# A change to a kernel

A Trainium2 kernel in Tile. Each change is traced through the code before it is run; then its result is given, and at the end why.

## The inputs

From the reference program:

~~~python
D_MODEL = 2048
BATCH = 1
SEQ = 256
DEPTH = 1
GRID_W = 64
CTX_LEN = 256
HEAD_DIM = 128
N_Q_HEADS = 16
N_KV_HEADS = 4
Q_PER_KV = N_Q_HEADS // N_KV_HEADS
WINDOW = 128
BLOCK = 128
ROPE_THETA = 10000.0
GLA_HEADS = 4
GLA_DK = D_MODEL // 2 // GLA_HEADS
GLA_DV = D_MODEL // GLA_HEADS
GLA_LOWRANK = 16
GLA_GATE_NORM = 16.0
GLA_CHUNK = 64
D_FF = 5632
CONV_W = 3
EPS = 1e-6
ATTN_WIDTH = N_Q_HEADS * HEAD_DIM
KV_WIDTH = N_KV_HEADS * HEAD_DIM
GLA_K_WIDTH = GLA_HEADS * GLA_DK
GLA_V_WIDTH = GLA_HEADS * GLA_DV
IN_SPLITS = (ATTN_WIDTH, KV_WIDTH, KV_WIDTH, GLA_K_WIDTH, GLA_K_WIDTH, GLA_V_WIDTH, GLA_V_WIDTH,
             GLA_LOWRANK, GLA_LOWRANK, D_MODEL, D_MODEL)
IN_WIDTH = sum(IN_SPLITS)
kernel_name = "hybrid_swa_gla_convffn_prefix_dit"
_drawn_inputs = setup_inputs
def setup_inputs(seed: int = 0) -> dict:
    key = jax.random.key(seed)
    ks = jax.random.split(key, 24)
    D, L = D_MODEL, DEPTH
    def nrm(k, shape, s):
        return jax.random.normal(k, shape, jnp.float32) * s
    return {
        "x": nrm(ks[0], (BATCH, SEQ, D), 1.0),
        "c": nrm(ks[1], (BATCH, D), 1.0),
        "ctx": nrm(ks[2], (BATCH, CTX_LEN, D), 1.0),
        "c_ctx": nrm(ks[3], (D,), 1.0),
        "w_mod": nrm(ks[4], (L, D, 6 * D), 0.5 * D ** -0.5),
        "b_mod": nrm(ks[5], (L, 6 * D), 0.02),
        "g_mix": 1.0 + nrm(ks[6], (L, D), 0.05),
        "w_in": nrm(ks[7], (L, D, IN_WIDTH), D ** -0.5),
        "q_norm": 1.0 + nrm(ks[8], (L, HEAD_DIM), 0.05),
        "k_norm": 1.0 + nrm(ks[9], (L, HEAD_DIM), 0.05),
        "attn_sink": nrm(ks[10], (L, N_Q_HEADS), 0.5),
        "w_gate_f": nrm(ks[11], (L, GLA_LOWRANK, GLA_K_WIDTH), GLA_LOWRANK ** -0.5),
        "b_gate_f": nrm(ks[12], (L, GLA_K_WIDTH), 0.1),
        "w_gate_b": nrm(ks[13], (L, GLA_LOWRANK, GLA_K_WIDTH), GLA_LOWRANK ** -0.5),
        "b_gate_b": nrm(ks[14], (L, GLA_K_WIDTH), 0.1),
        "gla_norm": 1.0 + nrm(ks[15], (L, GLA_DV), 0.05),
        "w_attn_o": nrm(ks[16], (L, ATTN_WIDTH, D), ATTN_WIDTH ** -0.5),
        "w_gla_o": nrm(ks[17], (L, GLA_V_WIDTH, D), GLA_V_WIDTH ** -0.5),
        "w_out": nrm(ks[18], (L, D, D), D ** -0.5),
        "g_ffn": 1.0 + nrm(ks[19], (L, D), 0.05),
        "w_up": nrm(ks[20], (L, D, 2 * D_FF), D ** -0.5),
        "conv_w": nrm(ks[21], (L, CONV_W, 2 * D_FF), CONV_W ** -0.5),
        "conv_b": nrm(ks[22], (L, 2 * D_FF), 0.02),
        "w_down": nrm(ks[23], (L, D_FF, D), D_FF ** -0.5),
    }
def setup_inputs(seed=0):
    import zlib
    import numpy as np
    out = dict(_drawn_inputs(seed))
    spreads = {}
    factors = {'b_mod': 2.771,
     'g_mix': 4.929,
     'q_norm': 8.0,
     'k_norm': 8.0,
     'attn_sink': 8.0,
     'w_gate_f': 3.885,
     'b_gate_f': 8.0,
     'w_gate_b': 4.315,
     'b_gate_b': 8.0,
     'gla_norm': 8.0,
     'g_ffn': 3.663,
     'conv_b': 8.0}
    for name, (base, spread) in spreads.items():
        noise = np.random.default_rng([zlib.crc32(name.encode()), seed]).standard_normal(out[name].shape)
        drawn = base * np.exp(spread * noise) if base else spread * noise
        out[name] = __import__('jax').numpy.asarray(drawn.astype(out[name].dtype))
    for name, factor in factors.items():
        out[name] = (out[name] * factor).astype(out[name].dtype)
    return out
~~~

## The kernel

This version passes the check below. Parts that the changes do not touch are left out, as marked.

~~~python
from contextlib import ExitStack
import numpy as np
import concourse.bass as bass
import concourse.tile as tile
from concourse import mybir
F32 = mybir.dt.float32
F32R = mybir.dt.float32r
U8 = mybir.dt.uint8
AF = mybir.ActivationFunctionType
ALU = mybir.AluOpType
AX = mybir.AxisListType
PSUM = bass.MemoryType.PSUM
P = 128
D = 2048
T = 256
KT = D // P
HD = 128
GRID_W = 64
EPS = 1e-6
NEG = -3.0e38
ORDERED = (mybir.EngineType.PE, mybir.EngineType.DVE, mybir.EngineType.Activation)
QA, KA, VA, QB, KB, VB, RB = 0, 2048, 2560, 3072, 4096, 5120, 7168
LR, GA, GB = 9216, 9248, 11296
LEAD = 4
NCOL = 128 + 4 * 88 + 16
WARM = (0, 8, 4, 3, 8)
MODB = [(t, 1) for t in range(4)] + [(t, 2) for t in range(4, 16, 2)]
DFF = 5632
SCALE = HD ** -0.5
def layer_kernel(ctx, tc, A, out):
    nc = tc.nc
    V, S, G, PE = nc.vector, nc.scalar, nc.gpsimd, nc.tensor
    pool = lambda *a, **k: ctx.enter_context(tc.tile_pool(*a, **k))
    cst = pool(name="cst", bufs=1)
    big = pool(name="big", bufs=16)
    wr = pool(name="wr", bufs=7)
    wh = pool(name="wh", bufs=3)
    f2 = pool(name="f2", bufs=1)
    sm = pool(name="sm", bufs=4)
    dram = pool(name="dram", bufs=1, space=bass.MemoryType.DRAM)
    acc = pool(name="acc", bufs=4, space=PSUM)
    ps = pool(name="ps", bufs=1, space=PSUM)
    w_in = A["w_in"][0]
    w_mod = A["w_mod"][0]
    F2_BUFS = {"fa": 4, "fb": 4, "fc": 6, "mod": 2}
    def M(name, shape, dt=F32):
        return big.tile(shape, dt, name=name, tag="M")
    def W2(tag, name, shape, dt=F32):
        return f2.tile(shape, dt, name=name, tag=tag, bufs=F2_BUFS[tag])
    def bank(name, shape=(P, 512), side=False):
        return ps.tile(list(shape), F32, name=name, tag="side" if side else "main", bufs=3 if side else 1)
    def split(hi, lo, src):
        S.activation(hi, src, AF.Copy)
        V.tensor_tensor(lo, src, hi.bitcast(F32), op=ALU.subtract)
    last, pin = [None], [None]
    def mm(*a, **k):
        last[0] = PE.matmul(*a, **k).ins
    def after(i):
        if pin[0] is not None:
            tc.add_manual_dep(i.ins, pin[0].name, mybir.DependencyInfo(
                mybir.DependencyClass.NoSync, mybir.DependencyReason.DATA), reason="place among the products")
        return i
    def mm_b(*a, **k):
        return after(PE.matmul(*a, **k))
    def turn_b(*a):
        return after(PE.transpose(*a))
    def here():
        return len(nc.cur_bb.bb.instructions)
    def in_order(start):
        before = {}
        for i in nc.cur_bb.bb.instructions[start:]:
            if i.engine in ORDERED:
                if i.engine in before:
                    tc.add_manual_dep(i, before[i.engine].name, mybir.DependencyInfo(
                        mybir.DependencyClass.NoSync, mybir.DependencyReason.DATA), reason="order of the program")
                before[i.engine] = i
    chain = [None]
    def load(dst, src):
        d = nc.sync.dma_start(dst, src).ins
        if chain and chain[-1] is None:
            chain[:] = [d]
        elif chain:
            tc.add_manual_dep(d, chain[-1].name, mybir.DependencyInfo(
                mybir.DependencyClass.NoSync, mybir.DependencyReason.DATA), reason="order of loads")
            chain[:] = [d]
        return d
    S.preload_act_table_set("natural_log_exp_and_others")
    cT = sm.tile([P, KT, 2], F32, name="cT", tag="t128", bufs=2)
    nc.scalar.dma_start(cT, A["k_cT"])
    sel = cst.tile([P, 34], F32, name="sel")
    nc.scalar.dma_start(sel, A["k_sel"])
    cols = cst.tile([P, NCOL], F32, name="cols")
    nc.scalar.dma_start(cols[:, 0:112], A["k_cols"][:, 0:112])
    ident = cst.tile([P, P], F32, name="ident")
    lmask = cst.tile([P, 7, P], U8, name="lmask")
    sink = cst.tile([P, 16], F32, name="sink")
    ones = cst.tile([P, P], F32, name="ones")
    cS = W2("fb", "cS", [P, KT, 32])
    ccol = cst.tile([P, KT], F32, name="ccol")
    bmod, gmix, gffn = cols[:, 0:96], cols[:, 96:112], cols[:, 112:128]
    cw0, cw1, cw2, cb = (cols[:, 128 + 88 * i:216 + 88 * i] for i in range(4))
    nbg = cols[:, 480:496]
    bsc1 = cst.tile([P, KT], F32, name="bsc1")
    bg_steps = []
    bg_rate = [0.0, 0.0]
    beside = []
    later = []
    count = [0]
    def defer(n, fn):
        later.append([n, fn])
    def flush():
        while later:
            later.pop(0)[1]()
    def tick():
        pin[0] = last[0]
        count[0] += 1
        for e in later:
            e[0] -= 1
        due = [e for e in later if e[0] < 0]
        later[:] = [e for e in later if e[0] >= 0]
        for e in due:
            e[1]()
        if beside:
            beside[2] += beside[1]
            while beside[2] >= 1.0:
                beside[2] -= 1.0
                next(beside[0], None)
        pace()
        pin[0] = None
    def pace():
        bg_rate[1] += bg_rate[0]
        while bg_rate[1] >= 1.0 and bg_steps:
            bg_rate[1] -= 1.0
            bg_steps.pop(0)()
    opening = [True]
    def wload(src):
        n = src.shape[0] // P
        raw = wr.tile([P, 2, 512], F32, name="raw", tag="raw")
        load(raw[:, 0:n, :], src.rearrange("(c p) d -> p c d", p=P))
        return raw
    def wsplit(src, raw=None):
        raw = raw or wload(src)
        with tc.high_priority():
            hi = wh.tile([P, 2, 512], F32R, name="whi", tag="whi")
            lo = wh.tile([P, 2, 512], F32R, name="wlo", tag="wlo")
            n = src.shape[0] // P
            split(hi[:, 0:n, :], lo[:, 0:n, :], raw[:, 0:n, :])
        return hi, lo
    def proj_nat(w, r0, c0, kts, lhs, evac, get=wsplit, spare=0, banks=None):
        go = banks is None
        if go:
            banks = [bank("acx", side=True) if i < spare else acc.tile([P, 512], F32, name="acc", tag="acc")
                     for i in range(len(lhs))]
        for k0 in kts[::2]:
            tick()
            nk = min(2, kts[-1] + 1 - k0)
            hi, lo = get(w[r0 + k0 * P:r0 + (k0 + nk) * P, c0:c0 + 512])
            for i, l in enumerate(lhs):
                for k in range(nk):
                    kt = k0 + k
                    ahi, alo = l(kt)
                    mm(banks[i], ahi, hi[:, k, :], start=(go and kt == kts[0]), stop=False)
                    mm(banks[i], alo, hi[:, k, :], start=False, stop=False)
            if opening[0]:
                pace()
            for i, l in enumerate(lhs):
                for k in range(nk):
                    kt = k0 + k
                    mm(banks[i], l(kt)[0], lo[:, k, :], start=False, stop=(evac is not None and kt == kts[-1]))
        if evac is None:
            return banks
        for i in range(len(lhs)):
            evac(i, banks[i])
    def proj_T(w, c0, kts, rhs, evac, get=wsplit, banks=None, spare=(), nf=4):
        n = len(rhs)
        per = 2 // n
        go = banks is None
        if go:
            banks = [bank("acx", side=True) if i in spare else acc.tile([P, 512], F32, name="acc", tag="acc")
                     for i in range(nf // per)]
        for k0 in kts[::2]:
            tick()
            nk = min(2, kts[-1] + 1 - k0)
            hi, lo = get(w[k0 * P:(k0 + nk) * P, c0:c0 + 512])
            for part in range(2):
                if part and opening[0]:
                    pace()
                for f in range(nf):
                    for k in range(nk):
                        kt = k0 + k
                        w_ = (lo if part else hi)[:, k, f * P:(f + 1) * P]
                        for i, r in enumerate(rhs):
                            b = (f % per) if n == 1 else i
                            o = banks[f // per][:, b * T:(b + 1) * T]
                            ahi, alo = r(kt)
                            mm(o, w_, ahi, start=(go and kt == kts[0] and b == 0 and part == 0),
                                      stop=(evac is not None and kt == kts[-1] and part == 1), skip_group_check=True)
                            if part == 0:
                                mm(o, w_, alo, start=False, stop=False, skip_group_check=True)
        if evac is None:
            return banks
        for i in range(len(banks)):
            evac(i, banks[i])
    def proj_pair(w, c0, kts, pair, banks, evac):
        for k0 in kts[::2]:
            tick()
            nk = min(2, kts[-1] + 1 - k0)
            hi, lo = wsplit(w[k0 * P:(k0 + nk) * P, c0:c0 + 512])
            for f in range(4):
                for k in range(nk):
                    mm(banks[f], hi[:, k, f * P:(f + 1) * P], pair(k0 + k),
                              start=(k0 + k == kts[0]), stop=False, skip_group_check=True)
            for f in range(4):
                for k in range(nk):
                    mm(banks[f][:, 0:T], lo[:, k, f * P:(f + 1) * P], pair(k0 + k)[:, 0, :],
                              start=False, stop=(k0 + k == kts[-1]), skip_group_check=True)
        for f in range(4):
            evac(f, banks[f])
    ALL = list(range(KT))
    def mod_both(b):
# ... lines 221 to 225 left out
        def get(i):
            raw = M("mraw", [P, nk, w])
            load(raw, src[i].rearrange("p (k w) -> p k w", k=nk))
            raws.append(raw)
        def step(i):
            if i == 0:
                a.append(bank(f"pm{b}", (P, w), side=True))
            for k in range(nk):
                kt = i * nk + k
                q = 32 * (kt % 4)
                PE.matmul(a[0][q:q + 32, :], cS[:, kt, :], raws[i][:, k, :], start=(kt < 4), stop=(kt >= 12))
            if i == 16 // nk - 1:
                copy()
        def copy():
            tr.append(W2("fb", "mtr", [P, w]))
            S.activation(tr[0], a[0], AF.Copy)
        def fold():
            pc = bank(f"pcol{b}", (P, 2, n, 2))
            for part in range(2):
                for j in range(n):
                    PE.matmul(pc[:, part, j, :], tr[0][:, (part * n + j) * P:(part * n + j + 1) * P], sel[:, 0:2],
                              start=True, stop=True)
            for part, dst, add in ((0, shift1, bmod), (1, scale1, bsc1)):
                V.tensor_tensor(dst[:, :, t0:t0 + n], pc[:, part].rearrange("p n s -> p s n"),
                                add[:, t0:t0 + n].unsqueeze(1).to_broadcast([P, 2, n]), op=ALU.add)
            d = scale1[:, :, t0:t0 + n]
            V.tensor_tensor(d, d, gmix[:, t0:t0 + n].unsqueeze(1).to_broadcast([P, 2, n]), op=ALU.mult)
        n_ = 16 // nk
        return [lambda i=i: get(i) for i in range(n_)], [lambda i=i: step(i) for i in range(n_)] + [fold]
    def matvec(parts, put=lambda fn: defer(3, fn)):
        seq = [(part, j, k0) for part in parts for j in range(part[4]) for k0 in range(0, KT, 2)]
        raws, a = {}, []
        def get(i):
            if i < len(seq) and i not in raws:
                (w, c0, _, _, _, _), j, k0 = seq[i]
                raws[i] = wload(w[k0 * P:k0 * P + 256, c0 + j * 512:c0 + (j + 1) * 512])
        def step(i):
# ... lines 263 to 275 left out
            if k0 == KT - 2:
                tr = W2("mod", "mtr", [P, 16, 32])
                V.transpose(tr.rearrange("p a c -> p (a c)"), a[0])
                rs = sm.tile([P, 16], F32, name="mrs", tag="mrs", bufs=2)
                V.tensor_reduce(rs, tr, op=ALU.add, axis=AX.X)
                def out():
                    pc = bank("pcl", (32, 16))
                    mm_b(pc, sel[:, 0:32], rs, start=True, stop=True)
                    pv = pc.rearrange("p (a b) -> p b a", b=4)
                    d = dst[:, 4 * j:4 * j + 4]
                    for b4 in range(4):
                        V.tensor_copy(d[32 * b4:32 * b4 + 32, :], pv[:, b4, :])
                    if b0 is not None:
                        V.tensor_tensor(d, d, bmod[:, b0 + j * 4:b0 + j * 4 + 4], op=ALU.add)
                put(out)
        return [lambda i=i: step(i) for i in range(len(seq))]
    def rows_from_cols(name, col):
        pt = bank("pt_" + name, (KT, P), side=True)
        turn_b(pt, col, ident)
        row = sm.tile([KT, P], F32, name="row", tag="t128", bufs=2)
        S.activation(row, pt, AF.Copy)
        d = dram.tile([KT, P], F32, name="d" + name)
        G.dma_start(d, row)
        r = M(name, [P, D])
        G.dma_start(r, d.rearrange("k p -> (k p)").partition_broadcast(P))
        return r
    shift1 = cst.tile([P, 2, KT], F32, name="shift1")
    scale1 = cst.tile([P, 2, KT], F32, name="scale1")
    shift2 = cst.tile([P, KT], F32, name="shift2")
    scale2 = cst.tile([P, KT], F32, name="scale2")
    gcol1 = cst.tile([P, KT], F32, name="gcol1")
    gcol2 = cst.tile([P, KT], F32, name="gcol2")
    s2w = cst.tile([P, 4], F32, name="s2w")
    def rms_scale(ss, n, shape):
        v = sm.tile(shape, F32, name="msq", tag="msq")
        r = sm.tile(shape, F32, name="rstd", tag="rstd")
        t = sm.tile(shape, F32, name="newt", tag="newt")
        V.tensor_scalar(v, ss, 1.0 / n, EPS, op0=ALU.mult, op1=ALU.add)
        S.activation(r, v, AF.Ln)
        S.activation(r, r, AF.Exp, scale=-0.5)
        V.tensor_tensor(t, r, r, op=ALU.mult)
        V.tensor_tensor(t, t, v, op=ALU.mult)
        V.tensor_scalar(t, t, -0.5, 1.5, op0=ALU.mult, op1=ALU.add)
        V.tensor_tensor(r, r, t, op=ALU.mult)
        return r
    def token_rows(tag, name, cols):
        pr = bank("pr", (P, T), side=True)
        for t in range(2):
            dg = sm.tile([P, P], F32, name="dg", tag="t128", bufs=2)
            V.tensor_scalar(dg, ident, cols[:, t:t + 1], None, op0=ALU.mult)
            PE.matmul(pr[:, t * P:(t + 1) * P], ones[:, 0:P], dg, start=True, stop=True)
        r = W2(tag, name, [P, T])
        S.activation(r, pr, AF.Copy)
        return r
    groups = MODB
    xr, rrow1 = [], []
    def load_tokens(s):
        for h in range(2):
            xr.append(M(f"xr{s}{h}", [P, 8, T]))
            for q in (0, 4):
                load(xr[-1][:, q:q + 4, :], A["k_cxT" if s else "k_xT"][h, :, q:q + 4, :])
    def token_sum(s, q, to):
        x_ = xr[2 * s + q // 2][:, 4 * (q % 2):4 * (q % 2) + 4, :]
        sq = wr.tile([P, 4, T], F32, name="sq4", tag="raw")
        S.activation(sq, x_, AF.Square)
        V.tensor_tensor(sq[:, 0:2, :], sq[:, 0:2, :], sq[:, 2:4, :], op=ALU.add)
        for k in range(2):
            PE.matmul(to, ones[:, 0:P], sq[:, k, :], start=(q == 0 and k == 0), stop=(q == 3 and k == 1))
        warm(WARM[0])
    cold = []
    def warm(n):
        if not cold:
            cold.append(acc.tile([P, 512], F32, name="warm", tag="acc"))
        for _ in range(n):
            PE.matmul(cold[0][:, 0:P], ones[:, 0:P], ones[:, 0:P], start=True, stop=True)
    def token_factors(s, ps_):
        vt = W2("fb", "vt", [P, 2, T])
        v, t = vt[:, 0, :], vt[:, 1, :]
        r = W2("fa", f"rrow{s}", [P, T])
        V.tensor_scalar(v, ps_, 1.0 / D, EPS, op0=ALU.mult, op1=ALU.add)
        S.activation(r, v, AF.Ln)
        S.activation(r, r, AF.Exp, scale=-0.5)
        yield
        V.tensor_tensor(t, r, r, op=ALU.mult)
        V.tensor_tensor(t, t, v, op=ALU.mult)
        V.tensor_scalar(t, t, -0.5, 1.5, op0=ALU.mult, op1=ALU.add)
        V.tensor_tensor(r, r, t, op=ALU.mult)
        rrow1.append(r)
    def h_tok(s, t):
        return lambda kt: (hh[s][kt // 8][:, kt % 8, t * P:(t + 1) * P],
                           hl[s][kt // 8][:, kt % 8, t * P:(t + 1) * P])
    def h_all(s):
        return lambda kt: (hh[s][kt // 8][:, kt % 8, :], hl[s][kt // 8][:, kt % 8, :])
    h_x = [h_tok(0, 0), h_tok(0, 1)]
    h_xc = h_x + [h_tok(1, 0), h_tok(1, 1)]
    def affine_split(hi, lo, xk, row, scale, shift):
        V.scalar_tensor_tensor(xk, xk, scale, row, op0=ALU.mult, op1=ALU.mult)
        S.activation(hi, xk, AF.Identity, bias=shift)
        V.scalar_tensor_tensor(lo, xk, shift, hi.bitcast(F32), op0=ALU.add, op1=ALU.subtract)
    def affine_group(ss, t0, n):
        los = []
        for kt in range(t0, t0 + n):
            for s in ss:
                if kt % 8 == 0:
                    hh[s].append(M(f"h{s}{kt // 8}hi", [P, 8, T], F32R))
                    hl[s].append(M(f"h{s}{kt // 8}lo", [P, 8, T], F32R))
                xk = xr[2 * s + kt // 8][:, kt % 8, :]
                hi, lo = hh[s][kt // 8][:, kt % 8, :], hl[s][kt // 8][:, kt % 8, :]
                sh = shift1[:, s, kt:kt + 1]
                V.scalar_tensor_tensor(xk, xk, scale1[:, s, kt:kt + 1], rrow1[s], op0=ALU.mult, op1=ALU.mult)
                S.activation(hi, xk, AF.Identity, bias=sh)
                los.append((lo, xk, sh, hi))
        for lo, xk, sh, hi in los:
            V.scalar_tensor_tensor(lo, xk, sh, hi.bitcast(F32), op0=ALU.add, op1=ALU.subtract)
    def add_to(dst, first):
        def evac(i, b):
            if first:
                if i % 2:
                    V.tensor_copy(dst(i), b)
                else:
                    S.activation(dst(i), b, AF.Copy)
            else:
                V.tensor_tensor(dst(i), dst(i), b, op=ALU.add)
        return evac
    hh, hl = [[], []], [[], []]
    mods = [mod_both(b) for b in range(len(MODB))]
    of_group = [[b for b, (t, _) in enumerate(MODB) if t0 <= t < t0 + n] for t0, n in groups]
    def prep(g):
        out = []
        for b in of_group[g]:
            gets, steps = mods[b]
            t, n = MODB[b]
            for i, f in enumerate(steps):
                out.append([gets[i] if i < len(gets) and b > 2 else None, f])
            out.append([None, lambda t=t, n=n: affine_group((0, 1), t, n)])
        gets = [o[0] for o in out if o[0]]
        lead = gets[:LEAD]
        rest = gets[LEAD:]
        todo = [lambda: [f() for f in lead]]
        for o in out:
            todo.append(lambda o=o, f=(rest.pop(0) if o[0] and rest else None): ((f and f()), o[1]()))
        return todo
    qb0 = [W2("fc", "qb0", [P, 512]) for _ in range(4)]
    kbt = M("kb0", [P, 4, 512])
    vb0 = M("vb0", [P, 4, 512])
    C0 = {"Q": QB, "Q0": QB, "Q1": QB + 512, "K": KB, "V": VB}
    runs, chunks = [], []
    for gi, (t0, n) in enumerate(groups):
        run = ["Q", "K", "V"] if n == 1 else ["Q0", "Q1", "K", "V"]
        runs.append(run[::-1] if gi % 2 else run)
        if n == 1:
            chunks.extend([(t0, 0), (t0, 1)][::-1 if gi % 2 else 1])
        else:
            chunks.extend([w_in[t0 * P:t0 * P + 256, C0[b]:C0[b] + 512] for b in runs[-1]])
    loaded, ready = [], []
    def fetch(n=1):
        for _ in range(n):
            if not chunks:
                return
            src = chunks.pop(0)
            if isinstance(src, tuple):
                kt, p = src
                raw = wr.tile([P, 2, 512], F32, name="raw", tag="raw")
                rows = w_in[kt * P:(kt + 1) * P]
                if p == 0:
                    load(raw.rearrange("p a b -> p (a b)"), rows[:, QB:QB + 1024])
                else:
                    load(raw[:, 0, :], rows[:, KB:KB + 512])
                    load(raw[:, 1, :], rows[:, VB:VB + 512])
                loaded.append(raw)
            else:
                loaded.append(wload(src))
    def halve():
        if loaded:
            raw = loaded.pop(0)
            hi = wh.tile([P, 2, 512], F32R, name="whi", tag="whi")
            lo = wh.tile([P, 2, 512], F32R, name="wlo", tag="wlo")
            split(hi, lo, raw)
            ready.append((hi, lo))
    def take(_=None):
        fetch()
        halve()
        return ready.pop(0)
    def take_one():
        pair = []
        def kv(i):
            def get(_):
                if not pair:
                    pair.append(take())
                return tuple(x[:, i:i + 1, :] for x in pair[0])
            return get
        return {"Q": lambda _: tuple(x.rearrange("p (o a) b -> p o (a b)", o=1) for x in take()),
                "K": kv(0), "V": kv(1)}
    opened = here()
    V.memset(ones, 1.0)
    V.memset(cS, 0.0)
    warm(WARM[1])
    ec = sm.tile([P, KT, 2], F32, name="ec", tag="t128", bufs=2)
    S.activation(ec, cT, AF.Exp, scale=-1.0)
    V.tensor_scalar(ec, ec, 1.0, None, op0=ALU.add)
    V.reciprocal(ec, ec)
    V.tensor_tensor(cS[:, :, 0:2], cT, ec, op=ALU.mult)
    load_tokens(0)
    load_tokens(1)
    for f in mods[0][0]:
        f()
    fetch(1)
    load(ident, A["k_ident"])
    load(cols[:, 112:NCOL], A["k_cols"][:, 112:NCOL])
    fetch(1)
    for f in mods[1][0]:
        f()
    fetch(2)
    load(lmask, A["k_lmask"])
    load(sink, A["attn_sink"][0].partition_broadcast(P))
    for f in mods[2][0]:
        f()
    sums = [bank("pss", (P, T), side=True) for _ in range(2)]
    for q in range(4):
        token_sum(0, q, sums[0])
    token_sum(1, 0, sums[1])
    fx = token_factors(0, sums[0])
    next(fx)
    token_sum(1, 1, sums[1])
    for _ in fx:
        pass
    token_sum(1, 2, sums[1])
    token_sum(1, 3, sums[1])
    for _ in token_factors(1, sums[1]):
        pass
    V.tensor_scalar(bsc1, bmod[:, 16:32], 1.0, None, op0=ALU.add)
    warm(WARM[2])
    for f in mods[0][1][:-1]:
        f()
        warm(WARM[3])
    first = loaded.pop(0)
    hi = wh.tile([P, 2, 512], F32R, name="whi", tag="whi")
    lo = wh.tile([P, 2, 512], F32R, name="wlo", tag="wlo")
    S.activation(hi, first, AF.Copy)
    mods[0][1][-1]()
    warm(WARM[4])
    affine_group((0, 1), 0, 1)
    V.tensor_tensor(lo, first, hi.bitcast(F32), op=ALU.subtract)
    ready.append((hi, lo))
    halve()
    def q_out(i0):
        return lambda i: qb0[i0 + i]
    outs = {"Q": q_out(0), "Q0": q_out(0), "Q1": q_out(2),
            "K": lambda i: kbt[:, i, :], "V": lambda i: vb0[:, i, :]}
    held, done = {}, set()
    for gi, (t0, n) in enumerate(groups):
        kts = ALL[t0:t0 + n]
        run = runs[gi]
        more = gi + 1 < len(groups)
        if gi == 0:
            V.tensor_copy(ccol, cS[:, :, 0])
            bg_steps.extend(mods[1][1] + [lambda: affine_group((0, 1), 1, 1)])
            bg_rate[:] = [1.0, -2.0]
        elif more:
            bg_steps.extend(prep(gi + 1))
            bg_rate[:] = [1.5 * len(bg_steps) / (2 * len(run)) + 0.01, 0.0]
        one = take_one()
        for b in run:
            keep = more and (b == "V" if gi % 2 == 0 else b[0] == "Q")
            banks = held.pop(b, None)
            if b == "Q0" and "Q" in held:
                q4 = held.pop("Q")
                banks, held["Q1"] = q4[0:2], q4[2:4]
            evac = None if keep else add_to(outs[b], b[0] not in done)
            get = one[b] if n == 1 else take
            if b == "V":
                r = proj_nat(w_in, 0, VB, kts, h_xc, evac, get, 2, banks)
            elif b == "K":
                r = proj_T(w_in, KB, kts, [h_all(0), h_all(1)], evac, get, banks)
            elif b == "Q":
                r = proj_T(w_in, QB, kts, [h_all(0)], evac, get, banks, (2, 3), 8)
            else:
                r = proj_T(w_in, C0[b], kts, [h_all(0)], evac, get, banks, (0, 1) if b == "Q1" else ())
            if keep:
                held[b] = r
            elif b != "Q0" or "Q1" not in run[run.index(b):]:
                done.add(b[0])
        while bg_steps:
            bg_steps.pop(0)()
    V.tensor_scalar(nbg, nbg, -1.0, None, op0=ALU.mult)
    in_order(opened)
    opening[0] = False
    chain.clear()
    wtm = M("wtm", [P, 1024])
    for j in range(4):
        G.dma_start(wtm[32 * j:32 * j + 16, :], A["w_gate_f"][0])
        G.dma_start(wtm[32 * j + 16:32 * j + 32, :], A["w_gate_b"][0])
    wgl = M("wgl", [P, 2048], F32R)
    wg = wgl[:, 0:1024]
    lr = wgl[:, 1024:2048].rearrange("p (d t) -> p d t", d=2)
    S.activation(wg, wtm, AF.Copy)
    V.tensor_tensor(wg[64:P, :], wtm[64:P, :], wg[64:P, :].bitcast(F32), op=ALU.subtract)
    wlr = W2("fb", "wlr", [P, KT, 32])
    G.dma_start(wlr, A["k_wlr"])
    pl = bank("plr")
    for k4 in range(4):
        for s in range(2):
            for part in (hh, hl):
                for k in range(4):
                    kt = 4 * k4 + k
                    PE.matmul(pl[32 * k:32 * k + 32, s * T:(s + 1) * T], wlr[:, kt, :],
                              part[s][kt // 8][:, kt % 8, :].bitcast(F32),
                              start=(k4 == 0 and s == 0 and part is hh),
                              stop=(k4 == 3 and part is hl), skip_group_check=True)
    lrp = W2("fb", "lrp", [P, 512])
    S.activation(lrp, pl, AF.Copy)
    pl = bank("plr2")
    for j in range(4):
        PE.matmul(pl[32 * j:32 * j + 32, :], sel[:, 0:32], lrp, start=True, stop=True)
    for d in range(2):
        mk = sel[:, 32 + d:33 + d]
        S.activation(lr[:, d, :], pl, AF.Identity, scale=mk)
        for q in (32, 96):
            r = lr[q:q + 32, d, :]
            V.scalar_tensor_tensor(r, pl[q:q + 32, :], mk[q:q + 32, :], r.bitcast(F32),
                                   op0=ALU.mult, op1=ALU.subtract)
    ssg = sm.tile([P, 4, 2], F32, name="ssg", bufs=1)
    og = []
    def q_evac(half):
        def eq(i, b):
            S.activation(qbt[:, half * 4 + 2 * i:half * 4 + 2 * i + 2, :],
                         b.rearrange("p (f t) -> p f t", f=2), AF.Copy, scale=1.0 / 16)
        return eq
    def gla_A(h, kb, qb, res):
        k_ = kb[:, (h % 2) * 2:(h % 2) * 2 + 2, 0:T]
        kc = kb[:, (h % 2) * 2:(h % 2) * 2 + 2, T:2 * T]
        q_ = qb[:, 2 * h:2 * h + 2, :]
        R = M("segs", [P, 4, 2, T])
        PF, SB, SX, PX = (R[:, i] for i in range(4))
        G.memset(R[:, 2:4], 0.0)
        gc = []
        for d in range(2):
            g_ = W2("fc", "gc", [P, 2, T])
            for dt in range(2):
                f = 2 * h + dt
                pz = bank("pz", side=True)
                mm_b(pz, wg[:, f * P:(f + 1) * P], lr[:, d, :], start=True, stop=True)
                b = nbg[:, d * 8 + f:d * 8 + f + 1]
                e = W2("fb", "ge", [P, 512])
                S.activation(e, pz, AF.Abs, scale=-1.0, bias=b)
                mn = W2("fb", "gm", [P, 512])
                S.activation(mn, pz, AF.Relu, scale=-1.0, bias=b)
                S.activation(e, e, AF.Exp, scale=-1.0)
                S.activation(e, e, AF.Ln, bias=ones[:, 0:1])
                V.tensor_tensor((PF if d == 0 else SB)[:, dt, :], mn[:, 0:T], e[:, 0:T], op=ALU.add)
                G.tensor_tensor(g_[:, dt, :], mn[:, T:2 * T], e[:, T:2 * T], op=ALU.add)
            gc.append(g_)
            yield
        at = sm.tile([P, 2, P], F32, name="at", tag="at", bufs=1)
        pa = bank("pa", (P, 2, P), side=True)
        for t in range(2):
            for dt in range(2):
                mm_b(pa[:, t, :], k_[:, dt, t * P:(t + 1) * P], q_[:, dt, t * P:(t + 1) * P],
                          start=(dt == 0), stop=(dt == 1))
        V.tensor_scalar(at, pa, 2.0, None, op0=ALU.mult)
        def halves(x, m):
            v = x.rearrange("p d (n two h) -> p (d n) two h", two=2, h=m)
            return v[:, :, 0, :], v[:, :, 1, :]
        def products(lv, q2, k2):
            pa = bank("pa", (P, 2, P), side=True)
            for t in range(2):
                tq = t if lv < 7 else 1 - t
                for dt in range(2):
                    mm_b(pa[:, t, :], k2[:, dt, t * P:(t + 1) * P],
                              q2[:, dt, tq * P:(tq + 1) * P], start=(dt == 0), stop=(dt == 1))
            if lv < 7:
                V.copy_predicated(at, lmask[:, lv:lv + 1, :].to_broadcast([P, 2, P]), pa)
            else:
                split(ats[0][:, 0], ats[0][:, 1], at)
                split(ats[1][:, 0], ats[1][:, 1], pa)
# ... lines 651 to 687 left out
        tot = sm.tile([P, 2], F32, name="tot", tag="tot", bufs=2)
# ... lines 689 to 698 left out
        V.tensor_tensor(kf, kf, kc, op=ALU.mult)
        V.tensor_tensor(kg, kg, kc, op=ALU.mult)
# ... lines 701 to 703 left out
        for t in range(2):
            for i, (kk, qq) in enumerate(((kf, q2), (kg, q3))):
                for dt in range(2):
                    mm_b(pa[:, t, :], kk[:, dt, t * P:(t + 1) * P], qq[:, dt, :],
                              start=(i == 0 and dt == 0), stop=(i == 1 and dt == 1))
        atc = [W2("fc", "atc", [P, 2, T], F32R) for _ in range(2)]
        split(atc[0], atc[1], pa)
        res.extend((ats, atc))
    def gla_o(h, a, vh, vl):
        ats, atc = a
# ... lines 714 to 731 left out
    def v_block(c0, name):
        vh, vl = M(name + "h", [P, 4, 512], F32R), M(name + "l", [P, 4, 512], F32R)
        proj_nat(w_in, 0, c0, ALL, h_xc, lambda i, b: split(vh[:, i, :], vl[:, i, :], b))
        return vh, vl
    w_up, w_down = A["w_up"][0], A["w_down"][0]
    sums = []
    def put_sum(fn):
        if up_stage:
            sums.append((count[0], fn))
        else:
            defer(3, fn)
    up_stage = []
    mods = [(w_mod, part * D, ccol, dst, 4, part * 16) for part, dst in
            ((2, gcol1), (3, shift2), (4, scale2), (5, gcol2))]
    bg_steps.extend(matvec(mods[:3], put_sum))
    bg_rate[:] = [0.3, 0.0]
    qbt = M("qb", [P, 8, T])
    for i in range(4):
        q_evac(i // 2)(i % 2, qb0[i])
    def with_gla(h, kb, block):
        res = []
        beside[:] = [gla_A(h, kb, qbt, res), 1.65, 0.0]
        v = block()
        for _ in beside[0]:
            pass
        beside.clear()
        return res, v
    def kb_block():
        kb = M("kb1", [P, 4, 512])
        proj_T(w_in, KB + 512, ALL, [h_all(0), h_all(1)], lambda i, b: S.activation(kb[:, i, :], b, AF.Copy))
        return kb
    a, kb1 = with_gla(0, kbt, kb_block)
    v = M("v0h", [P, 4, 512], F32R), M("v0l", [P, 4, 512], F32R)
    for i in range(4):
        split(v[0][:, i, :], v[1][:, i, :], vb0[:, i, :])
    gla_o(0, a, *v)
    for h in (1, 2, 3):
        a, v = with_gla(h, kb1 if h > 1 else kbt, lambda h=h: v_block(VB + h * 512, f"v{h}"))
        gla_o(h, a, *v)
    att = M("att", [P, 2048])
# ... lines 772 to 786 left out
    def norm_rope(b, r, t, tag):
# ... lines 788 to 791 left out
        s4 = sm.tile([P, 4], F32, name="s4", tag="s4")
        V.tensor_reduce(s4, sq.rearrange("p (h d) -> p h d", h=4), op=ALU.add, axis=AX.X)
        r4 = rms_scale(s4, HD, [P, 4])
        V.tensor_tensor(y, y, r4.unsqueeze(2).to_broadcast([P, 4, P]), op=ALU.mult)
# ... lines 796 to 803 left out
        V.tensor_tensor(z, z, y, op=ALU.add)
        return z
    kTh, kTl = M("kTh", [P, 4, 512], F32R), M("kTl", [P, 4, 512], F32R)
    def ka_evac(i, b):
        z = norm_rope(b, rk if i < 2 else None, i % 2, "fa")
        def turn():
            pt = bank("ptk", (P, 4, P))
            for h in range(4):
                turn_b(pt[:, h, :], z[:, h, :], ident)
            split(kTh[:, :, i * P:(i + 1) * P], kTl[:, :, i * P:(i + 1) * P], pt)
        defer(2 + i, turn)
# ... lines 815 to 818 left out
    def qa_block(g):
        qT = M("qT", [P, 2, 4, T], F32R)
        def evac(t, b):
            z = norm_rope(b, rq, t, "fc")
            def turn():
                pt = bank("ptq", (P, 4, P))
                for h in range(4):
                    turn_b(pt[:, h, :], z[:, h, :], ident)
                split(qT[:, 0, :, t * P:(t + 1) * P], qT[:, 1, :, t * P:(t + 1) * P], pt)
            defer(2 + t, turn)
        proj_nat(w_in, 0, QA + g * 512, ALL, h_x, evac)
        return qT
    def attend(g, qT):
# ... lines 832 to 834 left out
        for t in range(2):
            mx = sm.tile([P, 4], F32, name="mx", tag="mx")
            es = sm.tile([P, 4], F32, name="es", tag="es")
            ds_ = sm.tile([P, 4], F32, name="ds", tag="ds")
# ... lines 839 to 850 left out
            V.scalar_tensor_tensor(mx, mx, SCALE, sk, op0=ALU.mult, op1=ALU.max)
            V.tensor_tensor(es, sk, mx, op=ALU.subtract)
            V.tensor_scalar(mx, mx, -1.0, None, op0=ALU.mult)
            S.activation(es, es, AF.Exp)
# ... lines 855 to 884 left out
    def ga_block():
        proj_nat(w_in, 0, GA, ALL, h_x, lambda t, b: S.activation(m1[0][t], b, AF.Copy))
    for g in range(4):
        beside[:] = [attend(g, qTs), 1.4, -2.9]
        qTs = qa_block(g + 1) if g < 3 else ga_block()
        for _ in beside[0]:
            pass
        beside.clear()
    bg_rate[0] = 0.52
    glan = W2("fb", "glan", [P, 512])
# ... lines 895 to 897 left out
    gl = [M(f"gl{i}", [P, 8, T], F32R) for i in range(2)]
    def to_T(src, hi, lo, j, t):
        pt = bank("pto", (P, 4, P), side=True)
        for k in range(4):
            turn_b(pt[:, k, :], src[:, k * P:(k + 1) * P], ident)
        q4 = slice((j % 2) * 4, (j % 2) * 4 + 4)
        split(hi[j // 2][:, q4, t * P:(t + 1) * P], lo[j // 2][:, q4, t * P:(t + 1) * P], pt)
    for j in range(4):
        def rb_evac(t, b, j=j):
            o_ = og[j // 2][:, j % 2, t, :]
            s_ = W2("fc", "sr", [P, 512])
            S.activation(s_, b, AF.Silu)
            V.scalar_tensor_tensor(o_, o_, rg[:, j, t:t + 1], glan, op0=ALU.mult, op1=ALU.mult)
            V.tensor_tensor(s_, s_, o_, op=ALU.mult)
            defer(3 + t, lambda: to_T(s_, gh, gl, j, t))
        proj_nat(w_in, 0, RB + j * 512, ALL, h_x, rb_evac)
    def tok(hi, lo, t):
        return lambda kt: (hi[kt // 8][:, kt % 8, t * P:(t + 1) * P],
                           lo[kt // 8][:, kt % 8, t * P:(t + 1) * P])
    sig = []
    mh = [M(f"mh{i}", [P, 8, T], F32R) for i in range(2)]
    ml = [M(f"ml{i}", [P, 8, T], F32R) for i in range(2)]
    for j in range(4):
        if j:
            m1.append([W2("fc", "m1", [P, 512]) for _ in range(2)])
            proj_nat(w_in, 0, GA + j * 512, ALL, h_x, lambda t, b: S.activation(m1[-1][t], b, AF.Sigmoid))
        a1 = m1[-1]
        a2 = [W2("fc", "m2", [P, 512]) for _ in range(2)]
        def at_evac(t, b, a1=a1, j=j):
            if j == 0:
                S.activation(a1[t], a1[t], AF.Sigmoid)
            V.tensor_tensor(a1[t], b, a1[t], op=ALU.mult)
        proj_nat(A["w_attn_o"][0], 0, j * 512, ALL, [tok(oh, ol, 0), tok(oh, ol, 1)], at_evac)
        proj_nat(w_in, 0, GB + j * 512, ALL, h_x,
                 lambda t, b, a2=a2: sig.append(S.activation(a2[t], b, AF.Sigmoid)))
        def mg_evac(t, b, j=j, a1=a1, a2=a2):
            V.tensor_tensor(a2[t], b, a2[t], op=ALU.mult)
            V.tensor_tensor(a2[t], a2[t], a1[t], op=ALU.add)
            defer(3 + t, lambda: to_T(a2[t], mh, ml, j, t))
        if j == 3:
            gate1 = []
            defer(3, lambda: gate1.append(rows_from_cols("gate1", gcol1)))
        proj_nat(A["w_gla_o"][0], 0, j * 512, ALL, [tok(gh, gl, 0), tok(gh, gl, 1)], mg_evac)
    with tc.issue_after(sig[-1].ins):
        S.preload_act_table_set("natural_log_exp_and_others")
    assert not bg_steps
    x1 = [M(f"x1_{t}", [P, D]) for t in range(2)]
    for t in range(2):
        nc.sync.dma_start(x1[t], A["x"][0][t * P:(t + 1) * P, :])
    x1T = [M(f"x1T{i}", [P, 8, T]) for i in range(2)]
    ss1 = sm.tile([P, 2, 4], F32, name="ss1", bufs=1)
    defer(4, lambda: V.scalar_tensor_tensor(scale2, scale2, 1.0, gffn, op0=ALU.add, op1=ALU.mult))
    bg_steps.extend(matvec([(w_up, 0, shift2, s2w, 1, None)], put_sum))
    bg_rate[:] = [0.4, 0.0]
    h2u, h2, rrow2 = [], [], []
    for j in range(4):
        def wo_evac(t, b, j=j):
# ... lines 955 to 959 left out
            def turn():
# ... lines 961 to 965 left out
                if t:
                    h2u.append(M(f"h2u{j}", [P, 4, 2, T], F32R))
                    for k in range(4):
                        kt = 4 * j + k
                        xk = x1T[kt // 8][:, kt % 8, :]
                        hi, lo = h2u[j][:, k, 0, :], h2u[j][:, k, 1, :]
                        S.activation(hi, xk, AF.Copy, scale=scale2[:, kt:kt + 1])
                        V.scalar_tensor_tensor(lo, xk, scale2[:, kt:kt + 1], hi.bitcast(F32),
                                               op0=ALU.mult, op1=ALU.subtract)
            defer(1 + t, turn)
        proj_nat(A["w_out"][0], 0, j * 512, ALL, [tok(mh, ml, 0), tok(mh, ml, 1)], wo_evac)
    def second_norm():
        s1 = sm.tile([P, 2], F32, name="s1", bufs=1)
        V.tensor_reduce(s1, ss1, op=ALU.add, axis=AX.X)
        r1 = rms_scale(s1, D, [P, 2])
        def rows():
            pr = bank("pr", (P, T), side=True)
            for t in range(2):
                dg = sm.tile([P, P], F32, name="dg", tag="t128", bufs=2)
# ... lines 985 to 987 left out
            S.activation(rrow2[0], pr, AF.Copy)
            h2.extend(M(f"h2{i}", [P, 4, 2, T], F32R) for i in range(4))
            for kt in range(KT):
                xk = x1T[kt // 8][:, kt % 8, :]
# ... lines 992 to 997 left out
    def up_banks(side):
        if side:
            while sums and count[0] - sums[0][0] >= 4:
                defer(3, sums.pop(0)[1])
        two = [acc.tile([P, 512], F32, name="acc", tag="acc") for _ in range(2)]
        return two + [bank("accs", side=side or f) for f in range(2)]
    for half, blocks in enumerate((range(0, 6), range(6, 11))):
        n = len(blocks)
        ah, al = [], []
        for i, j in enumerate(blocks):
# ... lines 1008 to 1010 left out
            if j == 1:
                bg_steps.extend(matvec(mods[3:], put_sum))
                bg_rate[:] = [0.45, 0.0]
            u = [[W2("fc", "u", [P, 2, T]) for _ in range(2)] for _ in range(2)]
            def up_evac(f, b, side, j=j, u=u, i=i, ah=ah, al=al):
# ... lines 1016 to 1021 left out
                V.tensor_tensor(us, b[:, 0:T], us, op=ALU.add)
                if j == 0 and side == 0:
                    V.tensor_tensor(us, us, rrow2[0], op=ALU.mult)
                    S.activation(us, us, AF.Identity, bias=s2w[:, f:f + 1])
# ... lines 1026 to 1038 left out
            for side in range(2):
                hin = h2u if j == 0 and side == 0 else h2
                proj_pair(w_up, side * DFF + j * 512, ALL, lambda kt, hin=hin: hin[kt // 4][:, kt % 4, :, :],
                          up_banks(side), lambda f, b, side=side: up_evac(f, b, side))
        if half == 0:
            assert not bg_steps
            while sums:
                sums.pop(0)[1]()
            flush()
            gate2 = rows_from_cols("gate2", gcol2)
        for j in range(4):
            def dn_evac(t, b, j=j, half=half, gate2=gate2):
                js = slice(j * 512, (j + 1) * 512)
                y = W2("fc", "yd", [P, 512])
                V.tensor_tensor(y, b, gate2[:, js], op=ALU.mult)
                if half == 0:
                    V.tensor_tensor(x1[t][:, js], x1[t][:, js], y, op=ALU.add)
                else:
                    V.tensor_tensor(y, x1[t][:, js], y, op=ALU.add)
                    nc.sync.dma_start(out[0, t * P:(t + 1) * P, js], y)
# ... lines 1059 to 1084 left out
def _layouts(i):
    f = lambda n: np.asarray(i[n], dtype=np.float32)
    col = lambda v: v.reshape(-1, P).T
    tokens = lambda v: v.T.reshape(2, 8, P, T).transpose(0, 2, 1, 3)
    out = {"k_xT": tokens(f("x")[0]), "k_cxT": tokens(f("ctx")[0]),
           "k_cT": np.stack([col(f("c")[0]), col(f("c_ctx"))], axis=2),
# ... lines 1091 to 1101 left out
_INS = ["x", "w_mod", "w_in", "q_norm", "k_norm", "attn_sink",
        "w_gate_f", "w_gate_b", "gla_norm", "w_attn_o", "w_gla_o", "w_out",
        "w_up", "w_down"]
def kernel(**inputs):
# ... lines 1106 to 1113 left out
    for name, v in data.items():
        a = np.ascontiguousarray(v)
        arrays[f"in_{name}"] = a
        aps[name] = nc.dram_tensor(f"in_{name}", a.shape, mybir.dt.from_np(a.dtype), kind="ExternalInput").ap()
    out = nc.dram_tensor("out_0", (1, T, D), F32, kind="ExternalOutput").ap()
# ... lines 1119 to 1124 left out
~~~

## The check

Each version is built for the chip and then run in the instruction-level simulator with its race detector on. The run must end, and the outputs must be finite and agree with the reference within bounds. A version can fail by a data race, a semaphore race, a deadlock, NaN or inf, wrong values, a read of memory that it has not written, or a refusal by the build. The simulator fills memory that was never written with NaN and refuses most reads of bytes that still belong to an earlier tile. Tile gives a tile its slot at its first write; tiles of one tag take their slots in the order in which the code first writes them, while other ready work may be reordered; a deadlock over slots is found when the kernel is built. The race detector takes semaphore waits and drains, with what follows from them, as order. Queue order serves between TensorE's matmuls and transposes, except in the row-tile case below; on another engine it does not order a compute instruction's write after an earlier compute instruction's read, whatever the distance. It also counts as data races, when nothing orders them, two engines on one PSUM bank and 32-partition quadrant, reads included; two matmuls from different row tiles of one tiling mode into one bank and quadrant; and two Pool instructions in which different Q7 cores both read or both write the same 16 partitions, the cores being counted from each operand's start partition. A wait on an engine's compute instruction covers its earlier compute instructions. Most reads of SBUF or PSUM bytes last written under another tensor's name are refused, padding included.

## Change 1, to the kernel above

~~~diff
--- before.py
+++ after.py
@@ -23,7 +23,7 @@
 LR, GA, GB = 9216, 9248, 11296
 LEAD = 4
 NCOL = 128 + 4 * 88 + 16
-WARM = (0, 8, 4, 3, 8)
+WARM = (1, 8, 6, 4, 8)
 MODB = [(t, 1) for t in range(4)] + [(t, 2) for t in range(4, 16, 2)]
 DFF = 5632
 SCALE = HD ** -0.5
@@ -74,9 +74,12 @@
                     tc.add_manual_dep(i, before[i.engine].name, mybir.DependencyInfo(
                         mybir.DependencyClass.NoSync, mybir.DependencyReason.DATA), reason="order of the program")
                 before[i.engine] = i
-    chain = [None]
+    chain, gate = [None], []
     def load(dst, src):
         d = nc.sync.dma_start(dst, src).ins
+        for g in gate:
+            tc.add_manual_dep(d, g.name, mybir.DependencyInfo(
+                mybir.DependencyClass.NoSync, mybir.DependencyReason.DATA), reason="after the first input tiles")
         if chain and chain[-1] is None:
             chain[:] = [d]
         elif chain:
@@ -406,7 +409,7 @@
             gets, steps = mods[b]
             t, n = MODB[b]
             for i, f in enumerate(steps):
-                out.append([gets[i] if i < len(gets) and b > 2 else None, f])
+                out.append([gets[i] if i < len(gets) and b > 4 else None, f])
             out.append([None, lambda t=t, n=n: affine_group((0, 1), t, n)])
         gets = [o[0] for o in out if o[0]]
         lead = gets[:LEAD]
@@ -461,12 +464,14 @@
         def kv(i):
             def get(_):
                 if not pair:
-                    pair.append(take())
+                    pair.append(ready.pop(0))
                 return tuple(x[:, i:i + 1, :] for x in pair[0])
             return get
-        return {"Q": lambda _: tuple(x.rearrange("p (o a) b -> p o (a b)", o=1) for x in take()),
+        return {"Q": lambda _: tuple(x.rearrange("p (o a) b -> p o (a b)", o=1) for x in ready.pop(0)),
                 "K": kv(0), "V": kv(1)}
     opened = here()
+    G.memset(kbt[:, 0, 0:1], 0.0)
+    G.memset(vb0[:, 0, 0:1], 0.0)
     V.memset(ones, 1.0)
     V.memset(cS, 0.0)
     warm(WARM[1])
@@ -488,8 +493,6 @@
     fetch(2)
     load(lmask, A["k_lmask"])
     load(sink, A["attn_sink"][0].partition_broadcast(P))
-    for f in mods[2][0]:
-        f()
     sums = [bank("pss", (P, T), side=True) for _ in range(2)]
     for q in range(4):
         token_sum(0, q, sums[0])
@@ -503,6 +506,9 @@
     token_sum(1, 3, sums[1])
     for _ in token_factors(1, sums[1]):
         pass
+    for f in mods[2][0]:
+        f()
+    fetch(2)
     V.tensor_scalar(bsc1, bmod[:, 16:32], 1.0, None, op0=ALU.add)
     warm(WARM[2])
     for f in mods[0][1][:-1]:
@@ -515,8 +521,12 @@
     mods[0][1][-1]()
     warm(WARM[4])
     affine_group((0, 1), 0, 1)
-    V.tensor_tensor(lo, first, hi.bitcast(F32), op=ALU.subtract)
+    gate.append(V.tensor_tensor(lo, first, hi.bitcast(F32), op=ALU.subtract).ins)
     ready.append((hi, lo))
+    for f in mods[3][0]:
+        f()
+    gate.clear()
+    fetch(2)
     halve()
     def q_out(i0):
         return lambda i: qb0[i0 + i]
@@ -529,7 +539,13 @@
         more = gi + 1 < len(groups)
         if gi == 0:
             V.tensor_copy(ccol, cS[:, :, 0])
-            bg_steps.extend(mods[1][1] + [lambda: affine_group((0, 1), 1, 1)])
+        if gi == 1:
+            for f in mods[4][0]:
+                f()
+            fetch(2)
+        if n == 1:
+            t, n_ = groups[gi + 1]
+            bg_steps.extend(mods[gi + 1][1] + [halve, lambda t=t, n_=n_: affine_group((0, 1), t, n_), halve])
             bg_rate[:] = [1.0, -2.0]
         elif more:
             bg_steps.extend(prep(gi + 1))
~~~

### Trace

1. The diff, hunk by hunk.
 - `WARM` becomes `(1, 8, 6, 4, 8)`: more dummy matmuls into the one `cold` bank (tag `acc`).
 - `load` gains `gate`: manual edges from each gated SP load to an instruction in the list.
 - `prep`: gets are interleaved only for `b > 4`.
 - `take_one`: `ready.pop(0)` replaces `take()` for the n=1 groups, and two one-column Pool memsets of `kbt` and `vb0` (tag `M`) are added.
 - The loads of `mods[2]` move after the token sums, followed by `fetch(2)` (tag `raw`).
 - `gate.append(...)` holds the `lo` subtraction, then come the loads of `mods[3]`, `gate.clear()` and `fetch(2)`.
 - Group loop: `mods[4]` loads and `fetch(2)` at gi=1. For every n=1 group the background is `mods[gi+1]` steps, `halve`, `affine_group`, `halve`.

2. Warm matmuls. `token_sum` used to call `warm(0)` and now calls `warm(1)`. `cold` already holds a tile from `warm(WARM[1])`, and `V.memset(ones, 1.0)` precedes it. Each matmul has `start=True, stop=True`, writes `cold[0][:, 0:P]` and is never read. They land between the matmuls of the `pss` groups but in another bank, so the `first_mm` clearing, which the Trainium skill's PSUM page confines to the output's bank and quadrants, does not touch the sums. Full-height operands mean one row tile. The `acc` slot comes free after `warm(WARM[4])`, before the first projection.

3. Chunk bookkeeping: does every pop find the right chunk? n=1 groups give c0=Q, c1=KV, c2=KV, c3=Q, c4=Q, c5=KV, c6=KV, c7=Q. Groups 4 to 9 give c8..c31.
 - Before the loop: fetches 1+1+2, then 2, then 2 = c0..c7. c0 is split by hand and `halve()` splits c1. `ready` = [c0, c1], `loaded` = c2..c7.
 - gi=0, run Q, K, V: Q pops c0, K pops c1, V shares `pair`. Background halves c2 and c3.
 - gi=1, run V, K, Q: V pops c2 (KV), Q pops c3. c8 and c9 are fetched; c4 and c5 are halved.
 - gi=2: Q pops c4, K pops c5; c6 and c7 are halved. gi=3: V pops c6, Q pops c7; c8 and c9 are halved.
 - gi=4: `take` fetches c10, halves it, pops c8 (Q0). The 22nd take fetches c31, the 24th pops c31; `fetch` and `halve` do nothing on empty lists.
 `while bg_steps` drains each group, so the halves exist before the next pops. The order is right.

4. Are modulation loads each made once and before their steps? `mods[0]`, `[1]`, `[2]` in the opening, `[3]` under the gate, `[4]` at gi=1. `prep` is now reached only at gi≥4, with argument 5 or more, and `of_group[g]` is [g] since `groups = MODB`. `b > 4` therefore covers exactly 5..9. `mods[3]` steps run in gi=2 and `mods[4]` steps in gi=3. All follow their gets.

5. Affine order. The list is steps, fold, `halve`, `affine_group((0,1), t, n_)`, `halve`. The fold writes `shift1` and `scale1` for exactly the columns of group gi+1. Defaults bind `t` and `n_` at creation. For gi=3, `groups[4]` is (4, 2), and both kt 4 and 5 are prepared before gi=4 uses them.

6. `wh` slots (3 each for `whi`, `wlo`). gi=0 enters with c0, c1. Rate [1, -2] with a pace in each tick and one mid-block gives nothing in Q. For two step calls, K would run both, V's tick the fold and V's mid pace `halve` c2 (third slot); c3 comes in the drain, into c0's slot, whose last reader was in Q. If the hidden `nk` gives more steps, halves only come later. At gi=1, c4 takes c1's slot; c5 comes in the drain and takes c2's, done after K. gi=3 has more background entries, so its halves are later still. At gi=4 c10 takes c7's slot. Each release lies earlier in the ordered PE stream than the write that needs it.

7. `raw` slots (7). c0..c3 live leave three for the eight `sq4` tiles, each released by its sum matmuls. c4 and c5 come after all of them: six live. c6 takes the seventh and c7 waits for c0's slot, freed by the `hi` copy and the `lo` subtraction. Neither of those needs any load behind c7. At gi=1, c2 and c3 have been split, so c4..c7 plus c8, c9 are six.

8. `M` slots (16): can the early loads close a circle? Lines computing `nk` and `w` in `mod_both` are left out; `fold` shows a width of 2·n·128, and if a raw tile fills the 8 KiB slot then n=1 needs two tiles and n=2 four. This count is conditional on that.
 - `kbt`, `vb0`, four `xr`, m0, m1, m2 (two each) = 12; four h tiles from `affine_group` = 16.
 - m3 takes m0's two, released by `mods[0]` matmuls traced before the affine.
 - m4 at gi=1: two tiles take m1's slots, freed in gi=0. The other two need m2's, freed by `mods[2]` steps within gi=1, traced afterwards.
 The SP chain then stalls at the third m4 load, with c8 and c9 behind it. What does PE need before the `mods[2]` steps? Only c2, possibly c3, already split in gi=0, and m2, loaded long before. c8 is first halved in gi=3. The chain resumes without a cycle.

9. Later `M` demand: gi=4 brings four m5 tiles with six slots outside the ten fixed ones, m4 freed in gi=3. In gi=5 m6 is used up before `affine_group` at kt=8 writes four more h tiles; by then `xr` halves for kt 0..7 are dead (last use in gi=4). 2 + 2 + 8 = 12 leaves four for m7. The early memsets reserve two slots that are held by this time in either version.

10. The gate. It adds an edge from the SP load of m3 to a DVE instruction. `.ins` and `.name` are used as in `after`. It is NoSync, so it gives placement and no wait. Does anything need a wait there? m3 overwrites m0's slots, whose readers are PE matmuls; Tile tracks that release itself. The `lo` subtraction touches neither m0 nor m3. It depends on `first` and, through `in_order`, on the affine and fold work, fed by loads all before m3. The edge points backwards in program order, and nothing that the subtraction needs, load or slot, is queued behind m3, so the gate closes no cycle.

11. The Pool memsets. `kbt[:, 0, 0:1]` and `vb0[:, 0, 0:1]` are SBUF fp32, legal for Pool, both starting at partition 0, so each Q7 core keeps its own partitions, and they are different tiles. Later evacuations overwrite them: K with first=True at gi=0, V at gi=1 since "V" enters `done` only then. Tile tracks this write after write across engines. No zero survives.

12. PSUM under the new pacing. At gi=1, held V has two `side` banks and `pm2` takes the third; V is evacuated before Q takes two. At gi=2 held Q has two and `pm3` one; V takes two after Q's evacuation. At gi=3 `pm4` is written from K's tick on, with V evacuated and Q taking two. `pcol` alone is on `main`. Three side banks suffice throughout.

13. Weighing. Chunk order, load coverage and the slot rings all close. The riskiest new access is the third `mods[4]` load at gi=1, which stalls the SP chain until the `mods[2]` steps release m2; it closes because `bg_steps.extend(mods[gi + 1][1] + ...)` needs nothing queued behind it. A residue remains in the unseen tile sizes of `mod_both` and in the builder's treatment of a cross-engine NoSync edge. The forecast is a pass.

Verdict before the run: it passes the check (chance of passing: 90 in 100).

### Result

The version passed the check.

## Why change 1 passed

A near version deadlocked:

~~~text
DeadlockException: Deadlock detected!
Tile raw_174 (needed by I-175, InstDMACopy from kernel.py::79) is waiting for a slot of tag 'raw' (without tag= or offset=, a tile's tag is its name) of pool 'wr' (bufs=7); all of that tag's slots are held by raw_140, raw_144, raw_151, raw_154, raw_162, raw_164, raw_171.
If the tiles on a line above must be live at the same time, raise bufs= for their tag or give some of them another tag.
  line 1123, in kernel: with tile.TileContext(nc) as tc:
~~~

From that version to this one:

~~~diff
--- before.py
+++ after.py
@@ -75,7 +75,10 @@
                         mybir.DependencyClass.NoSync, mybir.DependencyReason.DATA), reason="order of the program")
                 before[i.engine] = i
-    chain = [None]
+    chain, gate = [None], []
     def load(dst, src):
         d = nc.sync.dma_start(dst, src).ins
+        for g in gate:
+            tc.add_manual_dep(d, g.name, mybir.DependencyInfo(
+                mybir.DependencyClass.NoSync, mybir.DependencyReason.DATA), reason="after the first input tiles")
         if chain and chain[-1] is None:
             chain[:] = [d]
@@ -468,4 +471,6 @@
                 "K": kv(0), "V": kv(1)}
     opened = here()
+    G.memset(kbt[:, 0, 0:1], 0.0)
+    G.memset(vb0[:, 0, 0:1], 0.0)
     V.memset(ones, 1.0)
     V.memset(cS, 0.0)
@@ -489,8 +494,4 @@
     load(lmask, A["k_lmask"])
     load(sink, A["attn_sink"][0].partition_broadcast(P))
-    for b in (2, 3, 4):
-        for f in mods[b][0]:
-            f()
-        fetch(2)
     sums = [bank("pss", (P, T), side=True) for _ in range(2)]
     for q in range(4):
@@ -506,4 +507,7 @@
     for _ in token_factors(1, sums[1]):
         pass
+    for f in mods[2][0]:
+        f()
+    fetch(2)
     V.tensor_scalar(bsc1, bmod[:, 16:32], 1.0, None, op0=ALU.add)
     warm(WARM[2])
@@ -518,6 +522,10 @@
     warm(WARM[4])
     affine_group((0, 1), 0, 1)
-    V.tensor_tensor(lo, first, hi.bitcast(F32), op=ALU.subtract)
+    gate.append(V.tensor_tensor(lo, first, hi.bitcast(F32), op=ALU.subtract).ins)
     ready.append((hi, lo))
+    for f in mods[3][0]:
+        f()
+    gate.clear()
+    fetch(2)
     halve()
     def q_out(i0):
@@ -532,4 +540,8 @@
         if gi == 0:
             V.tensor_copy(ccol, cS[:, :, 0])
+        if gi == 1:
+            for f in mods[4][0]:
+                f()
+            fetch(2)
         if n == 1:
             t, n_ = groups[gi + 1]
~~~

The easiest place to break was the `raw` ring: seven slots in pool `wr`, shared by the weight chunks and the `sq4` tiles of `token_sum`.

The near version ran `for b in (2, 3, 4)` with `fetch(2)` each time before the sums. With the four chunks fetched earlier, ten were due ahead of any `sq4`. In that order the seven holders in the message are the first seven chunks, and raw_174 is the eighth (matching names to chunks is likely, not printed).

The first slot to come free is that of `first`, and it needs `V.tensor_tensor(lo, first, ...)`. `in_order` puts that after `affine_group`, which reads `rrow1`, made from the token sums. Those need `sq4` tiles, whose first writes stand behind raw_174 in the tag. That closes the circle.

The passing version fetches only four chunks before the sums, leaving three slots for the eight `sq4` tiles. Two chunks follow the factors, and two follow the `lo` subtraction: the seventh takes the last free slot and the eighth takes that of `first`. The last `fetch(2)` waits for gi=1, after three more chunks (c1, c2 and c3) are split.

The deciding rule, that tiles of one tag are first written in code order, comes from the stated check. The message gives the full ring.

On a chip. No chip run of this version is shown, and a pass in the simulator leaves that open.

The trace in hindsight. Step 7 decides the case: four chunks live, three slots for the eight `sq4` tiles, six live after the next fetch, the seventh chunk in the last slot, the eighth in that of `first`. Recounted, these hold, as do the 32 chunks of step 3.

Step 13 ranks the third `mods[4]` load as riskiest, while the near run broke on `raw`. Steps 8 and 9 rest on left-out lines of `mod_both`, as step 8 says, and step 6 on an assumed number of step calls. The pass settles, for the build, that the `M` ring closes and that the cross-engine NoSync edge is accepted.

To carry over. When loads are moved ahead of other tiles of the same tag, count the slots filled before the first tile whose result is needed to release one of them. Here at most six chunks may be first written before the sums: each leaves the `sq4` tiles one slot fewer, and a seventh would leave them none.
